# A change to a kernel

A Trainium2 kernel in Tile. Each change is traced through the code before it is run; then its result is given, and at the end why.

## The inputs

From the reference program:

~~~python
D_MODEL = 1024
BATCH = 1
SEQ = 256
DEPTH = 2
PLE_DIM = 256
DIFF_HEADS = 8
DIFF_HEAD_DIM = 64
DIFF_V_DIM = 2 * DIFF_HEAD_DIM
MLA_HEADS = 8
MLA_Q_RANK = 384
MLA_KV_RANK = 256
MLA_NOPE_DIM = 64
MLA_ROPE_DIM = 32
MLA_V_DIM = 64
ROPE_THETA = 10000.0
REL_BUCKETS = 32
REL_MAX_DIST = 128
DENSE_FF = 2816
N_EXPERTS = 8
TOP_K = 2
EXPERT_FF = 3584
EXPERT_BLOCK = 128
Q_BLOCK = 128
EPS = 1e-5
DEEPNORM_ALPHA = (2.0 * DEPTH) ** 0.25
DEEPNORM_BETA = (8.0 * DEPTH) ** -0.25
N_DENSE = (DEPTH + 1) // 2
N_MOE = DEPTH // 2
DIFF_Q_COLS = DIFF_HEADS * 2 * DIFF_HEAD_DIM
DIFF_K_COLS = DIFF_HEADS * 2 * DIFF_HEAD_DIM
DIFF_V_COLS = DIFF_HEADS * DIFF_V_DIM
GATE_COLS = 2 * D_MODEL
IN_SIZES = (DIFF_Q_COLS, DIFF_K_COLS, DIFF_V_COLS, MLA_Q_RANK, MLA_KV_RANK, MLA_ROPE_DIM, GATE_COLS)
IN_SPLIT_IDX = [sum(IN_SIZES[:j + 1]) for j in range(len(IN_SIZES) - 1)]
IN_COLS = sum(IN_SIZES)
GRID_W = 64
EPS_2 = 1e-6
A_HEADS = 8
A_KV_HEADS = 2
A_HEAD_DIM = 64
A_BLOCK = 128
def setup_inputs(seed=0):
    out = dict(first_inputs(seed))
    for name, value in second_inputs(seed + 1).items():
        if name != "x":
            out[name + "_2"] = value
    return out
def setup_inputs(seed=0):
    import zlib
    import numpy as np
    out = dict(_drawn_inputs(seed))
    spreads = {}
    factors = {'b_gate': 4.847,
     'diff_subln_g': 3.43,
     'mla_q_norm_g': 4.995,
     'mla_kv_norm_g': 7.088,
     'q_norm_g_2': 8.0,
     'k_norm_g_2': 8.0}
    for name, (base, spread) in spreads.items():
        noise = np.random.default_rng([zlib.crc32(name.encode()), seed]).standard_normal(out[name].shape)
        drawn = base * np.exp(spread * noise) if base else spread * noise
        out[name] = jnp.asarray(drawn.astype(out[name].dtype))
    for name, factor in factors.items():
        out[name] = (out[name] * factor).astype(out[name].dtype)
    return out
~~~

## The kernel

This version passes the check below. Parts that the changes do not touch are left out, as marked.

~~~python
import math
from contextlib import ExitStack, contextmanager, nullcontext
import numpy as np
import concourse.bacc as _bacc
import concourse.bass as bass
import concourse.tile as _tile
from concourse import mybir
from concourse.bass_utils import run_bass_kernel_spmd
F32 = mybir.dt.float32
F32R = mybir.dt.float32r
BF16 = mybir.dt.bfloat16
I32 = mybir.dt.int32
U32 = mybir.dt.uint32
AF = mybir.ActivationFunctionType
OP = mybir.AluOpType
AX = mybir.AxisListType
D = 1024
S = 256
NT = 2
KD = D // 128
ALPHA = math.sqrt(2.0)
NEG = -1.0e30
def row_bc(ap, off, n, parts=128):
    return bass.AP(tensor=ap.tensor, offset=ap.offset + off, ap=[[0, parts], [1, n]])
class Net:
    def __init__(s, ctx, tc, A, out):
# ... lines 27 to 35 stand in the diff
        s.subs, s.subj = [], []
# ... lines 37 to 46 stand in the diff
            if raw or half:
                s.wb = pool("w", 1)
# ... lines 49 to 56 stand in the diff
    PRIO = 3000
# ... lines 58 to 84 left out
        return s.wb.tile(shape, dt, tag=tag, name=tag, bufs=extra)
    def _dma(s, j):
        ap, k, n = s.jobs[j]
        raw = s._wtile(j, s.edge_j, s.RAW, s.wx[0], [128, 2048], F32, "raw")
# ... lines 89 to 91 left out
    def _split(s, i):
        k0, k, n0, n = s.subs[i]
        raw = s.jobs[s.subj[i]][:, k0:k0 + k, n0:n0 + n]
# ... lines 95 to 98 left out
        with s.tc.high_priority(offset=s.PRIO):
# ... lines 100 to 103 left out
    def fill(s, ahead):
        last = min(s.n_used, len(s.subs) - 1)
        at = s.subj[last] + s.RAW + 1
# ... lines 107 to 119 left out
    def mm3(s, out, lh, ll, rh, rl, start, stop):
        mm = s.nc.tensor.matmul
        mm(out, lhsT=lh, rhs=rh, start=start, stop=False)
        mm(out, lhsT=lh, rhs=rl, start=False, stop=False)
        return mm(out, lhsT=ll, rhs=rh, start=False, stop=stop)
    def rsqrt(s, v, shape):
        nc = s.nc
        P = list(shape)
        y = s.sm.tile(P, F32, tag="rs_y", name="rs_y")
        t = s.sm.tile(P, F32, tag="rs_t", name="rs_t")
# ... lines 130 to 133 left out
            nc.vector.scalar_tensor_tensor(y, t, 1.5, y, op0=OP.add, op1=OP.mult)
# ... lines 135 to 142 stand in the diff
            s.last = nc.vector.scalar_tensor_tensor(y, t, 1.5, y, op0=OP.add, op1=OP.mult)
# ... lines 144 to 146 left out
    def split(s, h, l, src):
        s.nc.scalar.copy(h, src)
        s.nc.vector.tensor_tensor(out=l, in0=src, in1=h.bitcast(F32), op=OP.subtract)
    def tr(s, out, in_):
        k = in_.shape[0]
        return s.nc.tensor.transpose(out, in_, s.ident[:k, :k])
# ... lines 153 to 157 left out
        for tt in range(NT):
# ... lines 159 to 165 left out
    def make_xT(s, tt, src, halves=(0, 1)):
# ... lines 167 to 169 left out
        for g in halves:
            pt = s.ps([128, 4, 128], "sd")
            for c in range(4):
                s.tr(pt[:, c, :], src[:, (4 * g + c) * 128:(4 * g + c + 1) * 128])
            sl = (slice(None), slice(4 * g, 4 * g + 4), slice(tt * 128, tt * 128 + 128))
            s.split(s.xTh[sl], s.xTl[sl], pt)
    def t5_bias(s):
        nc, A = s.nc, s.A
        pos = A["positions"]
# ... lines 179 to 185 stand in the diff
                                                     ap=[[64, 4], [0, 32], [1, 64]]))
        nc.gpsimd.dma_start(pqi[:, 320:352], bass.AP(tensor=pos.tensor, offset=pos.offset,
# ... lines 188 to 207 left out
        for qt, nk, k0 in ((0, 32, 320), (1, 64, 256)):
            for b in range(nk // 8):
                U = s.tmp.tile([128, 8, 128], BF16, tag="m0", name="U")
                nc.vector.tensor_tensor(
# ... lines 212 to 218 stand in the diff
                                         rhs=dg[:, i, :], start=(i == 0), stop=(i == 2))
# ... lines 220 to 270 left out
    def feat_group(s, ps, xh, xl):
        mm = s.nc.tensor.matmul
# ... lines 273 to 298 left out
        r = s.tmp.tile([n, 128], F32, tag="m0", name="vecr")
        nc.gpsimd.dma_start(r, ap2d)
        pt = s.ps([128, n], "sd")
# ... lines 302 to 375 left out
        v = s.tmp.tile([128, 4, 64], F32, tag="m0", name="lamv")
        for j, nm in enumerate(("lambda_q1", "lambda_q2", "lambda_k1", "lambda_k2")):
# ... lines 378 to 385 left out
        nc.vector.tensor_scalar(s.nlam, s.nlam, -li, None, op0=OP.add)
# ... lines 387 to 393 stand in the diff
        nc.gpsimd.dma_start(sg, row_bc(A["diff_subln_g"], i * 128, 128))
# ... lines 395 to 401 left out
        ss = s.sm.tile([128, NT, 2], F32, tag="ss", name="ss")
# ... lines 403 to 411 left out
        for tt in range(NT):
# ... lines 413 to 417 left out
        R1 = s.reg.tile([128, 2, 8, 256], F32, tag="R1", name="dqk")
# ... lines 419 to 426 left out
        cT = s.reg.tile([128, 2, 5, 256], F32R, tag="R6b", name="cT")
        for tt in range(NT):
            tsl = slice(tt * 128, tt * 128 + 128)
            for c0, c1 in ((0, 3), (3, 5)):
                pt = s.ps([128, 4, 128], "sd")
                for c in range(c0, c1):
                    s.tr(pt[:, c - c0, :], cqn[:, tt, c * 128:c * 128 + 128])
                s.split(cT[:, 0, c0:c1, tsl], cT[:, 1, c0:c1, tsl], pt[:, :c1 - c0, :])
        R3 = s.reg.tile([128, 5120], F32, tag="R3", name="mla")
# ... lines 436 to 442 stand in the diff
                v = ps[tt][:, :384].rearrange("p (h d) -> p h d", h=4)
                nc.scalar.copy(qk[tt][:, 0, 4 * b:4 * b + 4, :], v)
        for tt in range(NT):
            v = qk[tt][:, 0, :, 64:96]
            s.rope(v, v, tt, 8)
        ukv = [s.w() for _ in range(2)]
        for tt in range(NT):
            tsl = slice(tt * 128, tt * 128 + 128)
            for b in range(2):
# ... lines 452 to 456 left out
                nc.scalar.copy(qk[tt][:, 1, 4 * b:4 * b + 4, 0:64], ps[:, :, 0:64])
                nc.scalar.copy(vm[:, tt, 4 * b:4 * b + 4, :], ps[:, :, 64:128])
            nc.vector.tensor_copy(qk[tt][:, 1, :, 64:96], kro[:, tt].to_broadcast([128, 8, 32]))
            for w, dst in ((0, qmT), (1, kmT)):
                for b in range(2):
                    pt = s.ps([128, 4, 128], "sd")
# ... lines 463 to 483 stand in the diff
            s.feat_group(ps, xh, xl)
            for b in range(2):
                c = 2 * g + b
                nc.scalar.activation(ga[:, c], ps[:, b], AF.Tanh, bias=bg[:, c:c + 1], scale=0.5)
        for g in range(4):
            ps = s.fps()
            s.feat_group(ps, xh, xl)
            th = s.tmp.tile([128, 2, 256], F32, tag="d0", name="th")
# ... lines 492 to 498 left out
        R1b = s.reg.tile([128, 2, 8, 256], F32R, tag="R1", name="mT")
# ... lines 500 to 507 left out
        gb = s.ln_load("ln_mix", i)
        s.out_proj(lambda c: (R1b[:, 0, c], R1b[:, 1, c]), 0.5 / ALPHA, lambda tt, n: s.layernorm(tt, n, gb))
        return s.ple_proj(i)
    def ple_proj(s, i):
        nc = s.nc
        p = s.A["p"][i, 0].rearrange("(t p) d -> p t d", p=128)
        pin = s.tmp.tile([128, NT, 256], F32, tag="m0", name="pin")
# ... lines 515 to 521 stand in the diff
            s.split(pT[:, 0, :, tsl], pT[:, 1, :, tsl], pt)
        pp = s.reg.tile([128, NT, 1024], F32, tag="R6b", name="pp")
        wp = [s.w() for _ in range(2)]
        for tt in range(NT):
            tsl = slice(tt * 128, tt * 128 + 128)
            for b in range(2):
# ... lines 528 to 531 left out
                          c == 0, c == 1)
# ... lines 533 to 539 stand in the diff
    def layernorm(s, tt, n, gb, done=None):
# ... lines 541 to 553 stand in the diff
            with s.behind(s.last):
              nc.vector.scalar_tensor_tensor(x(n), x(n), mv[:, 0:1], gb[:, 0, n * 512:n * 512 + 512], op0=OP.subtract, op1=OP.mult)
        for n in range(2):
            b = gb[:, 1, n * 512:n * 512 + 512]
            nc.vector.scalar_tensor_tensor(x(n), x(n), r, b, op0=OP.mult, op1=OP.add)
            if done is None:
                s.make_xT(tt, s.xt[:, tt], (n,))
            else:
                done(tt, n)
    def resid(s, tt, n, ps, scale, done):
        v = s.xt[:, tt, n * 512:n * 512 + 512]
        s.nc.vector.scalar_tensor_tensor(v, ps, scale, v, op0=OP.mult, op1=OP.add)
# ... lines 566 to 580 left out
    def ple_gate(s, pp):
        nc = s.nc
        s.share = 0
        for g in range(2):
            ps = s.tok_group(512, KD, s.xTh, s.xTl, 3 if g == 0 else 0)
            for tt in range(NT):
                th = s.tmp.tile([128, 512], F32, tag="d0", name="th")
                nc.scalar.activation(th, ps[tt], AF.Tanh, scale=0.5)
                v = pp[:, tt, g * 512:g * 512 + 512]
                nc.vector.scalar_tensor_tensor(v, th, 1.0, v, op0=OP.add, op1=OP.mult)
    def resid_base(s, pp):
        for tt in range(NT):
            s.nc.vector.scalar_tensor_tensor(s.xt[:, tt], pp[:, tt], 0.5 / ALPHA, s.xt[:, tt],
                                             op0=OP.mult, op1=OP.add)
    def ffn_dense(s, i, j, pp):
# ... lines 596 to 605 stand in the diff
            s.feat_group(p1, s.xTh, s.xTl)
            sil = s.tmp.tile([128, 2, 256], F32, tag="d0", name="sil")
# ... lines 608 to 612 left out
        gb = s.ln_load("ln_ffn", i)
# ... lines 614 to 616 left out
        for tt, n, ps in s.tok_parts(D, 22, xch, tail=3, tags=("mm", "sd")):
# ... lines 618 to 626 left out
    def router(s, j):
        nc, A = s.nc, s.A
        rw = s.tmp.tile([128, 64], F32, tag="m0", name="rw")
# ... lines 630 to 633 left out
        tri = s.tmp.tile([128, 2, 128], BF16, tag="a1", name="tri")
        nc.gpsimd.dma_start(tri[:, 0], A["c_tri"])
        nc.vector.memset(tri[:, 1], 1.0)
        io = s.reg.tile([128, 136], F32, tag="io", name="io")
        nc.gpsimd.iota(io[:, :128], pattern=[[1, 128]], base=0, channel_multiplier=0,
                       allow_small_or_imprecise_dtypes=True)
        sel = s.sm.tile([128, NT, 8], F32, tag="sel", name="sel", bufs=1)
        selb = s.sm.tile([128, NT, 8], BF16, tag="selb", name="selb", bufs=1)
# ... lines 642 to 648 stand in the diff
            lg = s.sm.tile([128, 8], F32, tag="lg", name="lg")
# ... lines 650 to 663 left out
            for k in range(2):
                nc.vector.tensor_scalar(o[:, k], io[:, 0:8], ixf[:, k:k + 1], None, op0=OP.is_equal)
# ... lines 666 to 668 left out
            nc.vector.scalar_tensor_tensor(s.gw[:, tt], o[:, 1], g[:, 3:4], s.gw[:, tt],
# ... lines 670 to 682 stand in the diff
        nc.vector.reduce_max(cmx, ps, axis=AX.X)
        s.cmax = s.sm.tile([128, 1], I32, tag="cmxi", name="cmxi", bufs=1)
        nc.vector.tensor_copy(s.cmax, cmx)
        s.io = io
    def moe(s, i, j, pp, last):
        nc, A = s.nc, s.A
        s.router(j)
        R3 = s.reg.tile([128, 2, NT, D], F32R, tag="R3", name="xs")
# ... lines 691 to 726 stand in the diff
                    v = s.xt[:, tt, n * 512:n * 512 + 512]
# ... lines 728 to 730 left out
        for e in range(8):
# ... lines 732 to 750 left out
                        sil = s.tmp.tile([128, 512], F32, tag="d0", name="sil")
# ... lines 752 to 755 left out
                pt = s.ps([128, 4, 128], "sd")
# ... lines 757 to 761 left out
            py = [s.ps([128, 512], "sd") for _ in range(2)]
# ... lines 763 to 768 left out
            Y = s.reg.tile([128, 2, D], F32R, tag="R6b", name="Y")
            for n in range(2):
                ns = slice(n * 512, n * 512 + 512)
# ... lines 772 to 782 stand in the diff
        cnt = nc.values_load(s.cmax[0:1, 0:1], min_val=0, max_val=256,
                             skip_runtime_bounds_check_because="an expert has at most all 256 tokens")
        w1 = A["expert_w1"][j].rearrange("e (k p) n -> e p k n", p=128)
        w3 = A["expert_w3"][j].rearrange("e (k p) n -> e p k n", p=128)
# ... lines 787 to 793 stand in the diff
        with s.tc.If(cnt > 128):
            with s.tc.For_i(0, 8) as e:
                P = s.reg.tile([128, NT, 128], F32, tag="R6b", name="P2")
                PT = s.tmp.tile([128, NT, 128], F32, tag="m0", name="PT2")
                X = s.reg.tile([128, KD, 128], F32, tag="R1", name="X2")
                rk = s.sm.tile([128, NT, 2], F32, tag="rk2", name="rk2", bufs=1)
                Pr = s.reg.tile([128, NT, 128], F32R, tag="R6a", name="P2r")
                for tt in range(NT):
                    nc.vector.tensor_scalar(rk[:, tt, 0:1], s.rank[:, tt, bass.ds(e, 1)], -128.0, None, op0=OP.add)
                    nc.vector.tensor_copy(rk[:, tt, 1:2], s.gw[:, tt, bass.ds(e, 1)])
                    nc.vector.tensor_scalar(P[:, tt], s.io[:, :128], rk[:, tt, 0:1], None, op0=OP.is_equal)
                    nc.vector.tensor_copy(Pr[:, tt], P[:, tt])
                    pt = s.ps([128, 128], "sd")
                    s.tr(pt, P[:, tt])
                    nc.vector.tensor_copy(PT[:, tt], pt)
                for c in range(KD):
                    ps = s.ps([128, 128], "at")
# ... lines 811 to 828 left out
                    sil = s.tmp.tile([128, 512], F32, tag="d0", name="sil")
                    nc.scalar.activation(sil, pss[0], AF.Silu)
                    nc.vector.tensor_tensor(out=sil, in0=sil, in1=pss[1], op=OP.mult)
                    pt = s.ps([128, 4, 128], "sd")
# ... lines 833 to 835 left out
                py = [s.ps([128, 512], "sd") for _ in range(2)]
# ... lines 837 to 852 left out
    def mla_attn(s, qT, kT, v, obT):
        nc = s.nc
        sc = (96.0) ** -0.5
        for qt in range(NT):
# ... lines 857 to 859 left out
# ... lines 860 to 866 stand in the diff
# ... lines 867 to 882 left out
                    pt = s.ps([128, 2, 128], "at")
# ... lines 884 to 893 left out
            def finish(ob=ob, qs=qs):
                pt = s.ps([128, 4, 128], "sd")
                for c in range(4):
                    s.tr(pt[:, c, :], ob[:, 2 * c:2 * c + 2, :].rearrange("p h d -> p (h d)"))
                s.split(obT[:, 0, :, qs], obT[:, 1, :, qs], pt)
            s.epi.append(finish)
    def diff_attn(s, i, qT, kT, dv, sg, oT):
        nc = s.nc
        on4 = s.reg.tile([128, 4, 4, 128], F32, tag="R6b", name="on")
        for qt in range(NT):
            kend = 128 * (qt + 1)
            nkt = qt + 1
# ... lines 906 to 912 stand in the diff
                for hp in range(2):
                    if hp == 1 and s.epi:
                        s.epi.pop()()
                    pss = [s.ps([128, 2, 256], "sd") for _ in range(2)]
# ... lines 917 to 922 left out
                    for hb in range(2):
# ... lines 924 to 939 left out
                        pt = s.ps([128, 2, 128], "at")
                        for kt in range(nkt):
                            s.steps.append(s.tr(pt[:, kt, :], e[:, 0, kt * 128:kt * 128 + 128]))
                        wT = s.tmp.tile([128, 2, 128], F32, tag="a1", name="wT")
# ... lines 944 to 950 stand in the diff
                    ri = s.sm.tile([128, 4], F32, tag="dri", name="dri")
                    nc.vector.reciprocal(ri, sm[:, :, 0])
                    for hh in range(4):
                        j = s.tmp.tile([128, 128], F32, tag="m0", name="j")
                        nc.scalar.activation(j, on[:, hh], AF.Square, scale=ri[:, hh:hh + 1], accum_out=ss[:, hh:hh + 1])
                    nc.vector.tensor_scalar(ss, ss, 1.0 / 128, 1e-5, op0=OP.mult, op1=OP.add)
                    r = s.rsqrt(ss, [128, 4])
# ... lines 958 to 961 left out
                    pt = s.ps([128, 4, 128], "sd")
                    for hh in range(4):
                        s.last_tr = s.tr(pt[:, hh], on[:, hh])
                    hs = slice(4 * hg, 4 * hg + 4)
                    s.split(oT[:, 0, hs, qs], oT[:, 1, hs, qs], pt)
# ... lines 967 to 993 stand in the diff
# ... lines 994 to 1025 left out
    def setup2(s):
# ... lines 1027 to 1034 left out
        s.half = s.reg.tile([128, 192], F32, tag="half", name="half")
# ... lines 1036 to 1045 left out
    def mix2(s, l):
# ... lines 1047 to 1054 left out
        for j, nm in enumerate(("q_norm_g_2", "k_norm_g_2", "dn_out_norm_g_2")):
# ... lines 1056 to 1062 stand in the diff
            a = 32 if i == 0 else 0
            z0 = 240 * i
            for tt in range(NT):
                if i == 0:
                    nc.scalar.copy(zb[:, tt], ps[tt][:, 0:32])
                th = s.tmp.tile([128, 512], F32, tag="d0", name="th")
# ... lines 1069 to 1085 left out
        AT = s.reg.tile([128, 1536], F32, tag="AT", name="AT")
# ... lines 1087 to 1093 stand in the diff
            for tt in range(NT):
                if n == 512:
                    v = qa[:, tt, 0:512].rearrange("p (c g d) -> p g c d", c=4, g=2)
                    for g in range(2):
                        nc.scalar.copy(v[:, g], ps[tt][:, 256 * g:256 * g + 256].rearrange("p (c d) -> p c d", c=4))
                else:
                    nc.scalar.copy(qa[:, tt, 512:640], ps[tt][:, 0:128])
# ... lines 1101 to 1107 stand in the diff
        for tt in range(NT):
# ... lines 1109 to 1112 left out
        next(dn)
# ... lines 1114 to 1120 stand in the diff
                with s.behind(s.pv if dst is G8 and g >= 3 else None):
                    s.feat_group(ps, xh, xl)
                nc.scalar.activation(dst[:, 2 * g:2 * g + 2], ps, AF.Tanh, scale=0.5)
        for g in range(4):
            gs = slice(2 * g, 2 * g + 2)
            pb = s.fps()
            with s.behind(s.pv):
                s.feat_group(pb, OA[:, 0], OA[:, 1])
# ... lines 1129 to 1140 left out
        gain = s.rms_gain("norm_ffn_g_2", l)
        s.out_proj(lambda c: (mT[c // 2][:, 0, c % 2], mT[c // 2][:, 1, c % 2]), 0.5,
                   lambda tt, n: s.rms_h(tt, n, gain))
    def grid_qk(s, tt, w, hg, r, qaT, kaT):
        nc = s.nc
        T = nc.gpsimd.tensor_tensor
        ss = s.sm.tile([128, 10, 1], F32, tag="gss", name="gss")
        hs = ((0, 8, "a1"), (8, 2, "xx"))
# ... lines 1149 to 1169 left out
        pt = s.ps([128, 4, 128], "at")
# ... lines 1171 to 1173 left out
        pt = s.ps([128, 128], "at")
        s.tr(pt, w[:, 8:10].rearrange("p g d -> p (g d)"))
        nc.scalar.copy(kaT[:, tsl], pt)
    def grid_attn(s, qaT, kaT, va, gr, OA):
        nc = s.nc
        for qi in range(NT):
            qs = slice(qi * 128, qi * 128 + 128)
            ob = s.tmp.tile([128, 8, 64], F32, tag="a0", name="ob")
            for cp in range(2):
                for g in range(2):
                    bs = slice(64 * g, 64 * g + 64)
                    ps = s.ps([128, 2, 256], "at")
# ... lines 1186 to 1188 left out
                    nm = s.sm.tile([128, 2], F32, tag="gnm", name="gnm")
# ... lines 1190 to 1197 left out
                    B = s.ps([128, 512], "at")
# ... lines 1199 to 1204 left out
                    po = B[:, :128].rearrange("p (c d) -> p c d", c=2)
# ... lines 1206 to 1213 left out
            pt = s.ps([128, 4, 128], "at")
# ... lines 1215 to 1217 left out
    def dn_out(s, gz):
        nc = s.nc
        OD = s.reg.tile([128, 2, 4, 256], F32R, tag="MC", name="odT")
        for tt in range(NT):
            o = s.O[:, tt]
            j = s.tmp.tile([128, 8, 64], F32, tag="a0", name="j")
            ss = s.sm.tile([128, 8, 1], F32, tag="oss", name="oss")
# ... lines 1225 to 1230 left out
            pt = s.ps([128, 4, 128], "sd")
# ... lines 1232 to 1235 left out
    def delta(s, l, cT, zb, sv, hg):
# ... lines 1237 to 1240 left out
        mm = nc.tensor.matmul
        reg, sm = s.reg, s.sm
        gb = sm.tile([128, NT, 2, 16], F32, tag="gb", name="gb", bufs=1)
# ... lines 1244 to 1263 left out
        P2 = sm.tile([128, 4, 2, 8], F32, tag="P2", name="P2", bufs=1)
# ... lines 1265 to 1273 left out
        ps = s.ps([128, 3, 32], "sd")
# ... lines 1275 to 1308 left out
                pt = s.ps([128, 4, 128], "sd")
# ... lines 1310 to 1312 left out
        def l2norm(b3, scale):
            ss = sm.tile([128, NT, 8, 1], F32, tag="nss", name="nss")
# ... lines 1315 to 1325 left out
                pt = s.ps([128, 4, 128], "sd")
# ... lines 1327 to 1336 left out
            ps = s.ps([128, 4, 2, 64], "sd")
# ... lines 1338 to 1354 left out
            ps = [s.ps([128, 2, 128], "sd") for _ in range(2)]
# ... lines 1356 to 1372 left out
        for hp in range(4):
# ... lines 1374 to 1377 left out
            for b4 in range(4):
# ... lines 1379 to 1381 left out
                nc.scalar.copy(dst, src)
# ... lines 1383 to 1389 stand in the diff
        nc.vector.memset(xd(X, 0, 0, 32, 1), 1.0)
        TS(xd(X, 1, 0, 16, 2), xd(Mb, 0, 1, 16, 2), -1.0, None, op0=OP.mult)
        Y = XP[:, 1, :256]
        for b_ in (2, 4, 8):
            q = 16 // b_
            st = 2 * b_ * 33
# ... lines 1396 to 1418 left out
        for ph in range(2):
            for o in range(0, 16, 4):
# ... lines 1421 to 1428 left out
                else:
# ... lines 1430 to 1435 left out
                    dst = bass.AP(tensor=X.tensor, offset=X.offset + (16 + o) * 32,
                                  ap=[list(X.ap[0]), [32, 4], [1, 16]])
                pv = XP[:, 0, :64 * k].rearrange("p (i j k) -> p i j k", i=sh[0], j=sh[1])
                T(out=pv, in0=in0, in1=in1, op=OP.mult)
                nc.vector.tensor_reduce(out=dst, in_=pv, axis=AX.X, op=OP.add, negate=ph == 1)
        xo = [reg.tile([128, 32, 4, 8], F32, tag="xv", name="xo", bufs=2) for _ in range(2)]
# ... lines 1442 to 1448 stand in the diff
        for hf in range(2):
            for par in range(2):
                (cp if hf else nc.scalar.copy)(Wc[H[hf], par::2], xs(0, H[hf], par))
        yield
        qk = reg.tile([128, 4, 4, 2, 64], F32, tag="qk", name="qk")
        for hp in range(4):
            decay(qk[:, hp], 1, hp, cpost, nc.gpsimd)
# ... lines 1456 to 1475 left out
        for hp in range(4):
            hs = h2s(hp)
# ... lines 1478 to 1487 left out
            psY = s.ps([128, 2, 2, 32], "sd")
# ... lines 1489 to 1491 left out
            Yc = s.tmp.tile([128, 2, 2, 32], F32, tag="m0", name="Yc")
            nc.scalar.copy(Yc, psY)
            psZ = s.ps([128, 2, 2, 32], "sd")
            for n in range(2):
                for h2 in range(2):
                    mm(psZ[:, n, h2], lhsT=L2[:, n, h2], rhs=Yc[:, n, h2], start=True, stop=True)
# ... lines 1498 to 1500 left out
            for i in range(4):
                copies[i](M[R32[i], :, :, 32 * (i % 2):32 * (i % 2) + 32], Wc[R32[i], :, hs])
            for hf in range(2):
# ... lines 1504 to 1510 stand in the diff
                                    in1=gb[:, tt, 0, 0:8, None].to_broadcast([128, 8, 64]))
# ... lines 1512 to 1518 left out
        def pair(hp, n):
                hs = h2s(hp)
                R, Se, x = Ma[:, hp], Sa[:, hp], xv[hp]
                f3 = lambda t: t.rearrange("p h d v -> p (h d v)")
                A = s.ps([128, 512], "sd")
# ... lines 1524 to 1534 left out
                    ck = s.tmp.tile([128, 2, 64], F32, tag="m0", name="ck")
# ... lines 1536 to 1546 left out
                po = s.ps([128, 2, 2, 64], "at")
# ... lines 1548 to 1583 left out
        live = []
# ... lines 1585 to 1599 left out
    def ffn2(s, l, done):
# ... lines 1601 to 1604 left out
        for r0, n in ((0, 88), (88, 44)):
# ... lines 1606 to 1612 stand in the diff
            for w in range(2):
                ps = s.fps()
                s.feat_group(ps, s.xTh, s.xTl)
                u = s.tmp.tile([128, 2, 256], F32, tag=("d0", "l0")[w], name="u", bufs=2)
# ... lines 1617 to 1626 left out
        for tt, n, ps in s.tok_parts(D, 22, xch, tail=3, tags=("mm", "sd")):
# ... lines 1628 to 1642 left out
    same = hf[:, None] == hf[None, :]
# ... lines 1644 to 1685 left out
def program(tc, A, out, stop=None):
    with ExitStack() as ctx:
# ... lines 1688 to 1693 left out
        for nm, f in stages:
            if not only2 or nm in ("mixb0", "b0"):
                f()
            if nm == "l1":
                s.edge_j, s.edge_i = len(s.jobs), len(s.subs)
            if stop and nm == stop.rstrip("x"):
                s.edge_j, s.edge_i = s.edge_j or len(s.jobs), s.edge_i or len(s.subs)
                break
# ... lines 1702 to 1708 stand in the diff
                    s.make_xT(tt, s.xt[:, tt])
                s.rope_tables()
                pp = s.mixer1(0)
                if not end("mix0"):
                    s.ffn_dense(0, 0, pp)
                    if not end("l0"):
                        pp = s.mixer1(1)
# ... lines 1716 to 1722 stand in the diff
                    for tt in range(NT):
                        for n in range(2):
                            s.rms_h(tt, n, gain)
                s.mix2(0)
                if not end("mixb0"):
                    last = end("b0")
                    if not last:
                        gain = s.rms_gain("norm_mix_g_2", 1)
# ... lines 1731 to 1747 left out
~~~

## The check

Each version is built for the chip and then run in the instruction-level simulator with its race detector on. The run must end, and the outputs must be finite and agree with the reference within bounds. A version can fail by a data race, a semaphore race, a deadlock, NaN or inf, wrong values, a read of memory that it has not written, or a refusal by the build. The simulator fills memory that was never written with NaN and refuses most reads of bytes that still belong to an earlier tile. Tile gives a tile its slot at its first write; tiles of one tag take their slots in the order in which the code first writes them, while other ready work may be reordered; a deadlock over slots is found when the kernel is built.

## Change 1, to the kernel above

~~~diff
--- before.py
+++ after.py
@@ -27,9 +27,12 @@
         s.tc, s.nc, s.A, s.out = tc, tc.nc, A, out
         s.const = ctx.enter_context(tc.tile_pool(name="const", bufs=1))
         s.wa = ctx.enter_context(tc.tile_pool(name="wa", bufs=1))
+        s.pm = ctx.enter_context(tc.tile_pool(name="psum", bufs=1, space=bass.MemoryType.PSUM))
+        s.sc = ctx.enter_context(tc.tile_pool(name="sc", bufs=2))
+        s.n_ps = 0
         s.wx = (0, 0)
         s.share, s.turn = 0, -9
-        s.st = [None, None]
+        s.st, s.hs = [None, None], [None, None]
         s.epi = []
         s.pace = None
         s.jobs = []
@@ -37,10 +40,9 @@
         s.edge_j = s.edge_i = 0
         s.n_dma = s.n_split = s.n_used = s.n_raw = 0
     @contextmanager
-    def region(s, name, raw, half, **banks):
+    def region(s, name, raw, half, third):
         with ExitStack() as e:
-            s.banks = banks
-            s.pm = e.enter_context(s.tc.tile_pool(name=name + "p", bufs=1, space=bass.MemoryType.PSUM))
+            s.third = third
             pool = lambda n, b: e.enter_context(s.tc.tile_pool(name=name + n, bufs=b))
             s.reg, s.sm, s.tmp = pool("r", 1), pool("s", 2), pool("t", 2)
             s.wx = (raw, half)
@@ -49,8 +51,12 @@
             yield
             s.wx = (0, 0)
     def ps(s, shape, tag="mm"):
-        return s.pm.tile(shape, F32, tag=tag, name=tag, bufs=s.banks[tag])
+        if tag == s.third:
+            s.n_ps += 1
+            tag = "ex" if s.n_ps % 3 == 0 else tag[:2]
+        return s.pm.tile(shape, F32, tag=tag, name=tag, bufs=s.BANKS[tag])
     RAW, HALF = 2, 3
+    BANKS = dict(mm=2, sd=3, at=2, ex=1)
     STAGGER = 8
     SHARE = 2
     TURN = 4
@@ -135,8 +141,8 @@
         return y
     def rsqrt1(s, v):
         nc = s.nc
-        y = s.sm.tile([128, 1], F32, tag="r1_y", name="r1_y")
-        t = s.sm.tile([128, 1], F32, tag="r1_t", name="r1_t")
+        y = s.sc.tile([128, 1], F32, tag="r1_y", name="r1_y")
+        t = s.sc.tile([128, 1], F32, tag="r1_t", name="r1_t")
         nc.vector.tensor_scalar(y.bitcast(I32), v.bitcast(I32), -0.5, 0x5f3759df - 0x40400000, op0=OP.mult, op1=OP.add)
         for _ in range(3):
             nc.vector.tensor_scalar(t, y, y, v, op0=OP.mult, op1=OP.mult)
@@ -179,7 +185,7 @@
         s.bias = s.reg.tile([128, 8, 384], F32, tag="bias", name="bias")
         tb = s.reg.tile([128, 1], F32, tag="tb", name="tb")
         nc.gpsimd.dma_start(tb, A["c_t5"])
-        pw = s.reg.tile([128, 2, 352], F32, tag="GA", name="pw")
+        pw = s.const.tile([128, 2, 352], F32, tag="Wc", name="pw")
         pqi, pf = pw[:, 0].bitcast(I32), pw[:, 1]
         nc.gpsimd.dma_start(pqi[:, 0:256], row_bc(pos, 0, 256))
         nc.gpsimd.dma_start(pqi[:, 256:320], bass.AP(tensor=pos.tensor, offset=pos.offset,
@@ -212,7 +218,7 @@
                     out=U, in0=pf[:, None, qt * 128:qt * 128 + 128].to_broadcast([128, 8, 128]),
                     in1=pf[:, k0 + 8 * b:k0 + 8 * b + 8, None].to_broadcast([128, 8, 128]),
                     op=OP.is_ge)
-                ps = s.ps([128, 8, 4, 8], "at")
+                ps = s.ps([128, 8, 4, 8], "at3")
                 for kk in range(8):
                     for i in range(3):
                         nc.tensor.matmul(ps[:, kk].rearrange("p g h -> p (g h)"), lhsT=U[:, kk, :],
@@ -387,7 +393,7 @@
     def mixer1(s, i):
         nc, A = s.nc, s.A
         li = 0.8 - 0.6 * math.exp(-0.3 * i)
-        ng = s.reg.tile([128, 640], F32, tag="R5", name="ng")
+        ng = s.const.tile([128, 640], F32, tag="OA", name="ng")
         nc.gpsimd.dma_start(ng[:, 0:384], row_bc(A["mla_q_norm_g"], i * 384, 384))
         nc.gpsimd.dma_start(ng[:, 384:640], row_bc(A["mla_kv_norm_g"], i * 256, 256))
         sg = s.reg.tile([128, 128], F32, tag="sg", name="sg")
@@ -436,7 +442,7 @@
         qmT = R3[:, 0:2048].rearrange("p (h t) -> p h t", h=8)
         kmT = R3[:, 2048:4096].rearrange("p (h t) -> p h t", h=8)
         vm = R3[:, 4096:5120].rearrange("p (t h d) -> p t h d", t=2, h=8)
-        qk = [s.reg.tile([128, 2, 8, 96], F32, tag=t, name="qk") for t in ("R2", "R4")]
+        qk = [p.tile([128, 2, 8, 96], F32, tag=t, name="qk") for p, t in ((s.const, "OA"), (s.reg, "R4"))]
         for b in range(2):
             ps = s.tok_group(384, 3, cT[:, 0], cT[:, 1])
             for tt in range(NT):
@@ -463,21 +469,21 @@
                     for c in range(4):
                         s.tr(pt[:96, c, :], qk[tt][:, w, 4 * b + c, :])
                     nc.vector.tensor_copy(dst[:96, 4 * b:4 * b + 4, tsl], pt[:96])
-        R5 = s.reg.tile([128, 2, 4, 256], F32R, tag="R5", name="obT")
+        R5 = s.const.tile([128, 2, 4, 256], F32R, tag="OA", name="obT")
         if i == 0:
             s.t5_bias()
         s.mla_attn(qmT, kmT, vm, R5)
         dproj(dkT)
-        dv = s.reg.tile([128, NT, 1024], F32, tag="R2", name="dv")
+        dv = [s.const.tile([128, 1024], F32, tag=t, name="dv") for t in ("O", "GZ")]
         for g in range(2):
             ps = s.tok_group(512, KD, xh, xl)
             for tt in range(NT):
-                nc.scalar.copy(dv[:, tt, g * 512:g * 512 + 512], ps[tt])
+                nc.scalar.copy(dv[tt][:, g * 512:g * 512 + 512], ps[tt])
         R3b = s.reg.tile([128, 2, 8, 256], F32R, tag="R3", name="oaT")
         s.steps = []
         s.diff_attn(i, dqT, dkT, dv, sg, R3b)
         s.pace = [0, 480]
-        ga = s.reg.tile([128, 8, 256], F32, tag="GA", name="ga")
+        ga = s.const.tile([128, 8, 256], F32, tag="Wc", name="ga")
         m = s.reg.tile([128, 8, 256], F32, tag="R4", name="m")
         for g in range(4):
             ps = s.fps()
@@ -515,7 +521,7 @@
         nc.gpsimd.dma_start(pin, p)
         pT = s.reg.tile([128, 2, 2, 256], F32R, tag="R6a", name="pT")
         for tt in range(NT):
-            pt = s.ps([128, 2, 128], "at")
+            pt = s.ps([128, 2, 128], "at3")
             for c in range(2):
                 s.tr(pt[:, c, :], pin[:, tt, c * 128:c * 128 + 128])
             tsl = slice(tt * 128, tt * 128 + 128)
@@ -533,7 +539,7 @@
                 nc.scalar.copy(pp[:, tt, bs], ps)
         return pp
     def ln_load(s, nm, i):
-        gb = s.reg.tile([128, 2, D], F32, tag="R5", name="gb")
+        gb = s.const.tile([128, 2, D], F32, tag="OA", name="gb")
         s.nc.gpsimd.dma_start(gb[:, 0], row_bc(s.A[nm + "_g"], i * D, D))
         s.nc.gpsimd.dma_start(gb[:, 1], row_bc(s.A[nm + "_b"], i * D, D))
         return gb
@@ -541,13 +547,13 @@
         nc = s.nc
         x = lambda n: s.xt[:, tt, n * 512:n * 512 + 512]
         if n == 0:
-            s.st[tt] = s.sm.tile([128, 2, 6], F32, tag="bn", name="bn")
+            s.st[tt] = s.sc.tile([128, 2, 6], F32, tag="bn", name="bn")
         nc.vector.bn_stats(s.st[tt][:, n], x(n))
         if n == 0:
             return
-        mv = s.sm.tile([128, 2], F32, tag="mv", name="mv")
+        mv = s.sc.tile([128, 2], F32, tag="mv", name="mv")
         nc.vector.bn_aggr(mv, s.st[tt])
-        ve = s.sm.tile([128, 1], F32, tag="ve", name="ve")
+        ve = s.sc.tile([128, 1], F32, tag="ve", name="ve")
         nc.vector.tensor_scalar(ve, mv[:, 1:2], 1e-5 / ALPHA ** 2, -0.5, op0=OP.add, op1=OP.mult)
         r = s.rsqrt1(ve)
         for n in range(2):
@@ -596,10 +602,9 @@
         nc = s.nc
         s.ple_gate(pp)
         s.resid_base(pp)
-        spec = (("R1", 8), ("R3", 8), ("R2", 4), ("R4", 4))
         act = []
-        for tag, n in spec:
-            t = s.reg.tile([128, 2, n, 256], F32R, tag=tag, name="act")
+        for tag, n in (("R1", 8), ("R3", 8), ("O", 2), ("GZ", 2), ("R4", 4)):
+            t = (s.const if n == 2 else s.reg).tile([128, 2, n, 256], F32R, tag=tag, name="act")
             act += [(t, c) for c in range(n)]
         for g in range(11):
             p1, p3 = s.fps(), s.fps()
@@ -642,7 +647,7 @@
         s.gw = s.sm.tile([128, NT, 8], F32, tag="gw", name="gw", bufs=1)
         for tt in range(NT):
             tsl = slice(tt * 128, tt * 128 + 128)
-            ps = s.ps([128, 8], "at")
+            ps = s.ps([128, 8], "at3")
             for c in range(KD):
                 w = slice(c * 8, c * 8 + 8)
                 s.mm3(ps, s.xTh[:, c, tsl], s.xTl[:, c, tsl], rws[:, 0, w], rws[:, 1, w], c == 0, c == KD - 1)
@@ -670,13 +675,13 @@
                                            op0=OP.mult, op1=OP.add)
         s.rank = s.sm.tile([128, NT, 8], F32, tag="rank", name="rank", bufs=1)
         for tt in range(NT):
-            ps = s.ps([128, 8], "at")
+            ps = s.ps([128, 8], "at3")
             if tt:
                 nc.tensor.matmul(ps, lhsT=tri[:, 1], rhs=selb[:, 0], start=True, stop=False)
             nc.tensor.matmul(ps, lhsT=tri[:, 0], rhs=selb[:, tt], start=tt == 0, stop=True)
             nc.vector.scalar_tensor_tensor(s.rank[:, tt], ps, 1.0, sel[:, tt], op0=OP.add, op1=OP.mult)
         nc.vector.tensor_scalar(s.rank, s.rank, -1.0, None, op0=OP.add)
-        ps = s.ps([128, 8], "at")
+        ps = s.ps([128, 8], "at3")
         for tt in range(NT):
             nc.tensor.matmul(ps, lhsT=tri[:, 1], rhs=selb[:, tt], start=tt == 0, stop=tt == 1)
         cmx = s.sm.tile([128, 1], F32, tag="cmx", name="cmx", bufs=1)
@@ -691,36 +696,36 @@
         for tt in range(NT):
             s.split(R3[:, 0, tt], R3[:, 1, tt], s.xt[:, tt])
         s.ple_gate(pp)
-        s.resid_base(pp)
-        P = s.reg.tile([128, NT, 8, 128], F32R, tag="R2", name="P")
+        P = [s.const.tile([128, 8, 128], F32R, tag=t, name="P") for t in ("O", "GZ")]
         PT = s.reg.tile([128, 8, 256], F32R, tag="R4", name="PT")
         for e in range(8):
             for tt in range(NT):
-                nc.vector.tensor_scalar(P[:, tt, e], s.io[:, :128], s.rank[:, tt, e:e + 1], None, op0=OP.is_equal)
+                nc.vector.tensor_scalar(P[tt][:, e], s.io[:, :128], s.rank[:, tt, e:e + 1], None, op0=OP.is_equal)
         for e2 in range(4):
-            pt = s.ps([128, 2, 2, 128], "at")
+            pt = s.ps([128, 2, 2, 128], "at3")
             for b in range(2):
                 for tt in range(NT):
-                    s.tr(pt[:, b, tt], P[:, tt, 2 * e2 + b].bitcast(F32))
+                    s.tr(pt[:, b, tt], P[tt][:, 2 * e2 + b].bitcast(F32))
             nc.scalar.copy(PT[:, 2 * e2:2 * e2 + 2].rearrange("p e (t c) -> p e t c", t=2), pt)
         s.moe_rest(j, R3)
+        s.resid_base(pp)
         def gather(e2):
             X = s.reg.tile([128, 2, KD, 256], F32R, tag="R1", name="xg")
             for hl in range(2):
                 for c2 in range(4):
-                    ps = s.ps([128, 2, 256], "at")
+                    ps = s.ps([128, 2, 256], "at3")
                     for b in range(2):
                         c = 2 * c2 + b
                         for tt in range(NT):
                             nc.tensor.matmul(ps[:, b], lhsT=R3[:, hl, tt, c * 128:c * 128 + 128],
-                                             rhs=P[:, tt, 2 * e2:2 * e2 + 2].rearrange("p e s -> p (e s)"),
+                                             rhs=P[tt][:, 2 * e2:2 * e2 + 2].rearrange("p e s -> p (e s)"),
                                              start=tt == 0, stop=tt == 1)
                     nc.scalar.copy(X[:, hl, 2 * c2:2 * c2 + 2], ps)
             return X
         def combine(e, Y, tts=range(NT)):
             for tt in tts:
                 for n in range(2):
-                    ps = s.ps([128, 512], "at")
+                    ps = s.ps([128, 512], "at3")
                     for hl in range(2):
                         nc.tensor.matmul(ps, lhsT=PT[:, e, tt * 128:tt * 128 + 128],
                                          rhs=Y[:, hl, n * 512:n * 512 + 512], start=hl == 0, stop=hl == 1)
@@ -772,11 +777,11 @@
                 s.split(Y[:, 0, ns], Y[:, 1, ns], py[n])
             pend = (e, Y)
         gb = s.ln_load("ln_ffn", i)
-        gain = s.rms_gain("norm_mix_g_2", 0, "R3")
+        gain = s.rms_gain("norm_mix_g_2", 0)
         for tt in range(NT):
             combine(*pend, (tt,))
             for n in range(2):
-                s.layernorm(tt, n, gb, lambda tt, n: last or s.rms_h(tt, n, gain, ("R2", "R1")))
+                s.layernorm(tt, n, gb, lambda tt, n: last or s.rms_h(tt, n, gain))
     def moe_rest(s, j, xs):
         nc, A = s.nc, s.A
         mm = nc.tensor.matmul
@@ -787,7 +792,7 @@
         w2 = A["expert_w2"][j].rearrange("e (k p) n -> e p k n", p=128)
         def load(w, e, k0, k, n0, n):
             s.n_raw += 1
-            t = s.reg.tile([128, 2048], F32, tag=("R5", "GA")[s.n_raw % 2], name="raw2")
+            t = s.const.tile([128, 2048], F32, tag=("OA", "Wc")[s.n_raw % 2], name="raw2")
             v = t.rearrange("p (o k n) -> p o k n", o=1, k=k)
             nc.sync.dma_start(v, w[bass.ds(e, 1), :, k0:k0 + k, n0:n0 + n].rearrange("o p k n -> p o k n"))
             return v[:, 0]
@@ -860,7 +865,7 @@
             mask = s.cmask if qt else s.cmask[:, 128:256]
             ob = s.tmp.tile([128, 8, 64], F32, tag="a2", name="ob", bufs=1)
             sums = s.sm.tile([128, 8], F32, tag="msum", name="msum")
-            po = s.ps([128, 8, 64], "at")
+            po = s.ps([128, 8, 64], "ex")
             for hp in range(4):
                 ps = s.ps([128, 2, 256], "sd")
                 s1 = s.tmp.tile([128, 2, 256], F32, tag="a0", name="s1", bufs=3)
@@ -906,7 +911,7 @@
             qs = slice(qt * 128, qt * 128 + 128)
             boff = 128 * qt
             for hg in range(2):
-                po = s.ps([128, 4, 128], "at")
+                po = s.ps([128, 4, 128], "ex")
                 ss = s.sm.tile([128, 4], F32, tag="dss", name="dss")
                 sm = s.sm.tile([128, 4, 2], F32, tag="smx", name="smx")
                 on = on4[:, 2 * qt + hg]
@@ -944,7 +949,7 @@
                         nc.scalar.copy(wT[:, :nkt], pt[:, :nkt])
                         for kt in range(nkt):
                             s.steps.append(nc.tensor.matmul(po[:, hh, :], lhsT=wT[:, kt, :],
-                                             rhs=dv[:, kt, h * 128:h * 128 + 128],
+                                             rhs=dv[kt][:, h * 128:h * 128 + 128],
                                              start=kt == 0, stop=kt == nkt - 1))
                 nc.scalar.copy(on, po)
                 def finish(on=on, ss=ss, sm=sm, hg=hg, qs=qs):
@@ -967,27 +972,27 @@
                 s.epi.append(finish)
         s.epi.pop()()
         s.steps.append(s.last_tr)
-    def rms_h(s, tt, n, gain, tags=("O", "GZ")):
+    def rms_h(s, tt, n, gain):
         nc = s.nc
         x = lambda n: s.xt[:, tt, n * 512:n * 512 + 512]
         if n == 0:
-            s.st[tt] = s.sm.tile([128, 2], F32, tag="r2", name="r2")
+            s.st[tt] = s.sc.tile([128, 2], F32, tag="r2", name="r2")
+            s.hs[tt] = s.const.tile([128, D], F32, tag=("O", "GZ")[tt], name="h")
         ss = s.st[tt]
-        j = s.tmp.tile([128, 512], F32, tag="d0", name="j")
-        nc.scalar.activation(j, x(n), AF.Square, accum_out=ss[:, n:n + 1])
+        nc.scalar.activation(s.hs[tt][:, n * 512:n * 512 + 512], x(n), AF.Square, accum_out=ss[:, n:n + 1])
         if n == 0:
             nc.vector.tensor_scalar(ss[:, 0:1], ss[:, 0:1], -0.5 / D, -0.5e-6, op0=OP.mult, op1=OP.add)
             return
-        v = s.sm.tile([128, 1], F32, tag="r2v", name="r2v")
+        v = s.sc.tile([128, 1], F32, tag="r2v", name="r2v")
         nc.vector.scalar_tensor_tensor(v, ss[:, 1:2], -0.5 / D, ss[:, 0:1], op0=OP.mult, op1=OP.add)
         r = s.rsqrt1(v)
-        h = s.reg.tile([128, D], F32, tag=tags[tt], name="h")
+        h = s.hs[tt]
         for n in range(2):
             ns = slice(n * 512, n * 512 + 512)
             nc.vector.scalar_tensor_tensor(h[:, ns], x(n), r, gain[:, ns], op0=OP.mult, op1=OP.mult)
             s.make_xT(tt, h, (n,))
-    def rms_gain(s, nm, l, tag="Wc"):
-        g = s.reg.tile([128, D], F32, tag=tag, name="g")
+    def rms_gain(s, nm, l):
+        g = s.const.tile([128, D], F32, tag="Wc", name="g")
         s.nc.gpsimd.dma_start(g, row_bc(s.A[nm], l * D, D))
         return g
     def jobs_mix2(s, l):
@@ -1056,7 +1061,7 @@
             nc.gpsimd.dma_start(hg[:, j], row_bc(A[nm], l * 64, 64))
         nc.vector.tensor_scalar(hg[:, 0], hg[:, 0], 0.125, None, op0=OP.mult)
         nc.vector.tensor_scalar(hg[:, 2], hg[:, 2], 0.5, None, op0=OP.mult)
-        gz = s.reg.tile([128, NT, 512], F32, tag="GZ", name="gz")
+        gz = s.const.tile([128, NT, 512], F32, tag="GZ", name="gz")
         zb = s.sm.tile([128, NT, 32], F32, tag="zb", name="zb", bufs=1)
         def zgate(i):
             ps = s.tok_group(272, KD, xh, xl, 3 if i == 0 else 0)
@@ -1087,7 +1092,7 @@
         va = AT[:, 0:256].rearrange("p (t d) -> p t d", t=2)
         qaT = AT[:, 256:1280].rearrange("p (c t) -> p c t", c=4)
         kaT = AT[:, 1280:1536]
-        qa = s.reg.tile([128, NT, 768], F32, tag="OA", name="qa")
+        qa = s.const.tile([128, NT, 768], F32, tag="OA", name="qa")
         gr = s.sm.tile([128, NT, 10, 1], F32, tag="gr", name="gr", bufs=1)
         for n in (512, 256):
             ps = s.tok_group(n, KD, xh, xl)
@@ -1101,7 +1106,7 @@
                     nc.scalar.copy(va[:, tt], ps[tt][:, 128:256])
         for tt in range(NT):
             s.grid_qk(tt, qa[:, tt, 0:640].rearrange("p (h d) -> p h d", d=64), hg, gr[:, tt], qaT, kaT)
-        OA = s.reg.tile([128, 2, 4, 256], F32R, tag="OA", name="oaT")
+        OA = s.const.tile([128, 2, 4, 256], F32R, tag="OA", name="oaT")
         s.grid_attn(qaT, kaT, va, gr, OA)
         zgate(1)
         gzh = gz.rearrange("p t (h d) -> p t h d", d=64)
@@ -1114,7 +1119,7 @@
         next(dn, None)
         OD = s.dn_out(gzh)
         m = s.reg.tile([128, 8, 256], F32, tag="C8", name="m")
-        G8 = s.reg.tile([128, 8, 256], F32, tag="Wc", name="G8")
+        G8 = s.const.tile([128, 8, 256], F32, tag="Wc", name="G8")
         for dst in (m, G8):
             for g in range(4):
                 ps = s.fps()
@@ -1383,7 +1388,7 @@
         Mb = reg.tile([128, 32, 32], F32, tag="E1", name="Mb")
         nc.vector.transpose(out=Mb, in_=Md.rearrange("p j n h -> p j (n h)"))
         X = reg.tile([128, 32, 32], F32, tag="E2", name="X")
-        XP = reg.tile([128, 2, 1024], F32, tag="Wc", name="XP")
+        XP = s.const.tile([128, 2, 1024], F32, tag="Wc", name="XP")
         nc.gpsimd.memset(X, 0.0)
         xd = lambda t, r, c, n, st: bass.AP(tensor=t.tensor, offset=t.offset + r * 32 + c,
                                             ap=[list(t.ap[0]), [st * 33, n]])
@@ -1442,7 +1447,7 @@
         for o, src in zip(xo, (X, X.rearrange("p i j -> p j i"))):
             nc.vector.transpose(out=o.rearrange("p b n h -> p b (n h)"), in_=src)
         xs = lambda w, rows, par: xo[((rows.start >= 64) != par) ^ w][rows, :, par::2].rearrange("p b n h -> p n h b")
-        Wa = reg.tile([128, 6, 8, 32], F32, tag="Wc", name="Wa")
+        Wa = s.const.tile([128, 6, 8, 32], F32, tag="Wc", name="Wa")
         Wc, Wm = Wa[:, 0:4], Wa[:, 4:6]
         for i in range(4):
             (nc.scalar.copy if i % 2 else cp)(Wm[R32[i]], xs(0, R32[i], i in (0, 3)))
@@ -1504,7 +1509,7 @@
                 r0 = 64 * hf
                 TS(M[r0:r0 + 32, hf::2, :, 32:64], psZ[r0:r0 + 32], -1.0, None, op0=OP.mult)
                 nc.scalar.mul(M[r0 + 32:r0 + 64, 1 - hf::2, :, 0:32], psZ[r0 + 32:r0 + 64], -1.0)
-        s.O = reg.tile([128, NT, 8, 64], F32, tag="O", name="O")
+        s.O = s.const.tile([128, NT, 8, 64], F32, tag="O", name="O")
         vf = reg.tile([128, NT, 8, 64], F32, tag="C4", name="vf")
         for tt in range(NT):
             nc.gpsimd.tensor_tensor(out=vf[:, tt], in0=cv[:, tt, 2], op=OP.mult,
@@ -1606,7 +1611,7 @@
             s.vec_T(fw[r0:r0 + n], n, "fcw", cw[:, r0:r0 + n])
         act = []
         for tag, n in (("C8", 4), ("C4", 2), ("CV", 6), ("QK", 4), ("MC", 4), ("OA", 4)):
-            t = s.reg.tile([128, 2, n, 256], F32R, tag=tag, name="act")
+            t = (s.const if tag == "OA" else s.reg).tile([128, 2, n, 256], F32R, tag=tag, name="act")
             act += [(t, c) for c in range(n)]
         for g in range(11):
             us = []
@@ -1702,7 +1707,7 @@
         s.setup()
         end = lambda nm: stop is not None and stop.rstrip("x") == nm
         if not only2:
-            with s.region("one", 2, 1, mm=2, sd=3, at=3):
+            with s.region("one", 2, 1, "at3"):
                 s.setup1()
                 s.fill(0)
                 for tt in range(NT):
@@ -1716,7 +1721,7 @@
                         if not end("mix1"):
                             s.moe(1, 0, pp, end("l1"))
         if not (end("mix0") or end("l0") or end("mix1") or end("l1")):
-            with s.region("two", 0, 0, mm=3, sd=3, at=2):
+            with s.region("two", 0, 0, "mm"):
                 s.setup2()
                 if only2:
                     gain = s.rms_gain("norm_mix_g_2", 0)
~~~

### Trace

1. Hunks in order.
 - `__init__`: one PSUM pool `s.pm`, a pool `sc` (bufs=2), a counter `n_ps` and `s.hs`.
 - `region`/`ps`: `third` replaces `banks`; `BANKS` is mm=2, sd=3, at=2, ex=1.
 - `rsqrt1`, `layernorm`, `rms_h`: small tiles move to `sc`.
 - `t5_bias`: `pw` goes to const `Wc`, and a PSUM tag becomes "at3".
 - `mixer1`: `ng`, `qk[0]` and `obT` go to const `OA`; `dv` is two tiles in `O`/`GZ`; `ga` goes to `Wc`.
 - `ple_proj`, `router`: "at" becomes "at3".
 - `ln_load`: `gb` goes to `OA`.
 - `ffn_dense`: `R2` with 4 chunks becomes `O` and `GZ` with 2 each.
 - `moe`: `P` is two tiles in `O`/`GZ`; `s.resid_base(pp)` moves below `s.moe_rest(j, R3)`; `gain` and the `rms_h` tags change.
 - `moe_rest`: `raw2` goes to `OA`/`Wc`.
 - `mla_attn`, `diff_attn`: `po` takes "ex"; `dv[kt]` indexing.
 - `rms_h`/`rms_gain`: Square writes into `h` (`O`/`GZ`); the gain is in `Wc`.
 - `mix2`, `delta`, `ffn2`: `GZ`, `OA`, `Wc`, `O` move to const. `program`: the region calls change.

2. PSUM count. 2+3+2+1 = 8 slots, one bank each: `[128, 512]` F32 is 2048 B. That equals the 8 banks of 2 KiB that the Trainium skill's PSUM page gives. In region two, successive "mm" requests cycle through mm, mm, ex, so any three in a row have three slots, as with the former mm=3. In region one, "at3" requests cycle through at, at, ex. "at3" is not printed in any region-two function, so `BANKS["at3"]` is never indexed.

3. Does `po` in the single "ex" slot wait on itself? In `diff_attn` each round ends with `nc.scalar.copy(on, po)`, ahead of the next round's first matmul; the deferred `finish` captures `on`, not `po`. In `mla_attn`, `finish(ob=ob, qs=qs)` captures no `po` either, so the read falls inside the `qt` iteration; its lines are left out.

4. `OA` in `mixer1`. `ng` is 640·4 = 2560 B, `qk[0]` 2·8·96·4 = 6144 B, `obT` 8192 B, `gb` 8192 B. `cT` is built from `cqn[:, tt, c*128...]` with c up to 4, covering all 640 normalised columns, so `ng` has served before `nc.scalar.copy(qk[tt][:, 0, ...` makes the first `qk[0]` write. The last printed read of `qk[0]` is `s.tr(pt[:96, c, :], qk[tt][:, w, ...])`, ahead of `mla_attn`, which fills `obT`. The chain moves forward only.

5. `O`/`GZ`. `dv[kt]` is 1024·4 = 4096 B, `act` with n=2 is 2·2·256·4 = 4096 B, `P[tt]` is 8·128·4 = 4096 B. The `act` chunks sum to 8+8+2+2+4 = 24, the same as before and enough for 22. For kt=0 the matmul reads `dv[0]`, filled by `dv[tt]` at tt=0, which is the same token tile as the former `dv[:, kt]`.

6. `rms_h`. For n=0 Square writes `hs[tt][:, 0:512]`, for n=1 columns 512 to 1023; then `scalar_tensor_tensor` overwrites `h`, and `make_xT` reads it after that. In `moe` this takes the slots of `P`, whose last reader is `gather`; `combine` uses `PT` and `Y`, not `P`. Tile adds the cross-engine waits. Every byte read has been written.

7. Space. Region one loses R2, R5 and GA (8 KiB each) and gains OA 8192 + Wc 8192 + O 4096 + GZ 4096, which is the same 24 KiB. Region two already held those four tags. `sc` adds only a few hundred bytes. The whole total cannot be formed from the printed lines.

8. The moved `resid_base(pp)`. Its statement reads `pp[:, tt]` and updates `s.xt[:, tt]`. Which slot holds `pp`, and who else needs it in between? `ple_proj` has `pp = s.reg.tile([128, NT, 1024], F32, tag="R6b", name="pp")`, and `s.reg` is `pool("r", 1)`: one slot. `moe(1, 0, pp, ...)` receives this tile, `ple_gate(pp)` rewrites it, and `resid_base(pp)` is its last use.
 Between them now stands `s.moe_rest(j, R3)`, whose loop has `P = s.reg.tile([128, NT, 128], F32, tag="R6b", name="P2")`, first written by `nc.vector.tensor_scalar(P[:, tt], s.io[:, :128], ...)`. So `P2` requires the R6b slot while `pp` still has a reader further down.
 Before the change, `resid_base(pp)` ran before `P` and `moe_rest`, so `pp` was released first.

9. Could the scheduler hoist `resid_base` above the `If` and so free R6b? `If` contents are scheduled as one unit, so `resid_base` cannot slip inside it; it would have to go wholly before it. It writes `s.xt`. `moe_rest` computes the overflow tokens' expert output, and its product has to reach the residual; the lines after `py` (837 to 852) are left out, so the accumulation into `s.xt` is inferred. With that write, `resid_base` must follow the `If` (a write after a write on `s.xt`), while `P2` inside the `If` must follow `pp`'s release, which follows `resid_base`. The cycle closes: P2 → pp release → resid_base → xt update in the `If` → P2.
 The runtime condition `cnt > 128` does not help, since slots are assigned when the kernel is built.

10. Could `P2` take the slot without waiting? The release of `pp` depends on all its accessors, `resid_base` included, and bufs is 1, so there is no second slot. The later `Y` in R6b comes after both and is not involved. The other tags in `moe_rest` are free by then: R1, R6a and m0 have no holder with a later reader, and `OA`/`Wc` (`raw2`) follow `gb` and `ga`, both finished in `mixer1(1)`. Only R6b is trapped.

11. Weighing. Slots, banks, indices and first writes elsewhere close on printed lines. The move of `resid_base` below `moe_rest` keeps `pp` alive in the single R6b slot across a loop that needs that slot. That is independent of data and timing and would be met at the build as a slot deadlock. The one escape is a hidden tail of `moe_rest` that leaves `s.xt` untouched, which is unlikely. The forecast is a deadlock found when the kernel is built.

Verdict before the run: it deadlocks (chance of passing: 4 in 100).

### Result

The version deadlocked.

~~~text
DeadlockException: Deadlock detected!
Tile wh_9063 (needed by I-9065, InstTensorCopy from kernel.py::106) is waiting for a slot of tag 'wh' (without tag= or offset=, a tile's tag is its name) of pool 'onew' (bufs=1); all of that tag's slots are held by wh_8468.
Tile raw_9108 (needed by I-9109, InstDMACopy from kernel.py::96) is waiting for a slot of tag 'raw' (without tag= or offset=, a tile's tag is its name) of pool 'wa' (bufs=2); all of that tag's slots are held by raw_8466, raw_9039.
Tile wh_9051 (needed by I-9053, InstTensorCopy from kernel.py::106) is waiting for a slot of tag 'wh' (without tag= or offset=, a tile's tag is its name) of pool 'wa' (bufs=3); all of that tag's slots are held by wh_8450, wh_8484, wh_9041.
Tile P2_8569 (needed by I-8556, BassTileConditionalBlock from kernel.py::799) is waiting for a slot of tag 'R6b' of pool 'oner' (bufs=1); all of that tag's slots are held by pp_8185.
Tile raw_9086 (needed by I-9087, InstDMACopy from kernel.py::96) is waiting for a slot of tag 'raw' (without tag= or offset=, a tile's tag is its name) of pool 'onew' (bufs=2); all of that tag's slots are held by raw_8432, raw_9061.
Tile ex_9011 (needed by I-9012, InstMatmult from kernel.py::720) is waiting for a slot of tag 'ex' (without tag= or offset=, a tile's tag is its name) of pool 'psum' (bufs=1); all of that tag's slots are held by ex_8993.
If the tiles on a line above must be live at the same time, raise bufs= for their tag or give some of them another tag.
  line 1749, in kernel: with _tile.TileContext(nc, schedule_with_timeline_sim=True) as tc:
~~~

## Trying a fix

Steps 8 and 9 found it: P2_8569, needed by conditional block I-8556, waits for tag R6b of pool oner (bufs=1), held by pp_8185. The repair places pp's last use, `s.resid_base(pp)`, before `s.moe_rest(j, R3)`; directly above it keeps most of the move.

~~~diff
--- before.py
+++ after.py
@@ -708,6 +708,6 @@
                     s.tr(pt[:, b, tt], P[tt][:, 2 * e2 + b].bitcast(F32))
             nc.scalar.copy(PT[:, 2 * e2:2 * e2 + 2].rearrange("p e (t c) -> p e t c", t=2), pt)
+        s.resid_base(pp)
         s.moe_rest(j, R3)
-        s.resid_base(pp)
         def gather(e2):
             X = s.reg.tile([128, 2, KD, 256], F32R, tag="R1", name="xg")
~~~

With `resid_base` ahead of the conditional block, `pp` is released before `P2` asks for R6b, and the base is again in `s.xt` before any expert output. Between `ple_gate` and this place only O, GZ, R4 and a PSUM tag are taken, so nothing printed needs R6b there. No bytes or slots are added. The remaining risk is a second fault behind this one: the SBUF total, the shared ex slot, or an ordering in a left-out line. Chance of passing: 85 in 100.

The patched version passed the check.

The run confirms that `resid_base` ahead of `moe_rest` lets the build finish and the outputs agree. It was not run on a chip. The patch cures the fault and gives up one part of the change, the place of `resid_base` below `moe_rest`; the call stays below `P` and `PT`. The forecast's "before any expert output" leans, for `moe_rest`, on left-out lines. No single other hunk is proven alone.

## Why change 1 failed

A one-slot tag cannot serve a tile inside an `If` while the slot's holder still has a use that is ordered after that `If`. This follows from the code's one-buffer `s.reg` and from slots being assigned when the kernel is built, with the block scheduled as one unit.

In the earlier kernel the order of calls protected these lines: `resid_base` came before `moe_rest`, so `pp` was released before the block asked for its slot.

On a chip. The build stops while the instructions are being ordered, so no program exists and nothing reaches a chip.

The trace in hindsight. Step 8 decided it by asking who else needs R6b between `ple_gate(pp)` and the moved call. Step 9's edge through `s.xt` rested on left-out lines and was marked as inferred; both runs fit it, and neither prints it. Step 4's claim that `ng` has served also leans on left-out lines, as does step 3's reading of `mla_attn`. Step 10's list of the other tags in `moe_rest` covers only its printed lines. So step 11's statement that everything elsewhere closes on printed lines was too strong, and step 7 itself says that the whole space total cannot be formed from them.

The recounts hold: 2+3+2+1 = 8 banks, 8+8+2+2+4 = 24 chunks, 4096 B for each `dv` and `P` tile and each two-chunk `act` tile, and 24 KiB lost against 24 KiB gained.

Step 10 holds: R6b has no second slot. The trace named no second fault, and the patched version showed none.

To carry over. When a call that is the last use of a tile is moved below another block, list the tags that the block allocates, including inside an `If`. If one of them is that tile's tag and no buffer is spare, the build deadlocks when a dependency also orders the call after the block; without such a dependency the call may still be scheduled first.
